# A change to a kernel

A Trainium2 kernel in Tile. Each change is traced through the code before it is run; then its result is given, and at the end why.

## The inputs

From the reference program:

~~~python
D_MODEL = 1024
BATCH = 1
SEQ = 1024
DEPTH = 1
N_MIXERS = 2
N_ATTN_LAYERS = (DEPTH + N_MIXERS - 1) // N_MIXERS
N_FOURIER_LAYERS = DEPTH // N_MIXERS
N_DIFF_HEADS = 8
DIFF_HEAD_DIM = D_MODEL // N_DIFF_HEADS // 2
DIFF_V_DIM = 2 * DIFF_HEAD_DIM
Q_BLOCK = 128
N_FOURIER_GROUPS = 4
FOURIER_GROUP_DIM = D_MODEL // N_FOURIER_GROUPS
N_EXPERT_GROUPS = 4
EXPERTS_PER_GROUP = 4
N_EXPERTS = N_EXPERT_GROUPS * EXPERTS_PER_GROUP
EXPERT_TOP_K = 2
D_EXPERT = D_MODEL // 2
N_ADA = 6
ADA_INIT_SCALE = 0.5
EPS = 1e-6
kernel_name = "hybrid_diffattn_fnet_hmoe_adaln"
_drawn_inputs = setup_inputs
def setup_inputs(seed: int = 0) -> dict:
    key = jax.random.key(seed)
    ks = jax.random.split(key, 24)
    D = D_MODEL
    def nrm(k, shape, scale):
        return jax.random.normal(k, shape, jnp.float32) * scale
    return {
        "x": nrm(ks[0], (BATCH, SEQ, D), 1.0),
        "c": nrm(ks[1], (BATCH, D), 1.0),
        "ada_w": nrm(ks[2], (DEPTH, D, N_ADA * D), ADA_INIT_SCALE * D ** -0.5),
        "ada_b": nrm(ks[3], (DEPTH, N_ADA * D), 0.02),
        "norm_mix": 1.0 + nrm(ks[4], (DEPTH, D), 0.02),
        "norm_ffn": 1.0 + nrm(ks[5], (DEPTH, D), 0.02),
        "attn_w_in": nrm(ks[6], (N_ATTN_LAYERS, D, 3 * D), D ** -0.5),
        "attn_lam_q1": nrm(ks[7], (N_ATTN_LAYERS, DIFF_HEAD_DIM), 0.1),
        "attn_lam_k1": nrm(ks[8], (N_ATTN_LAYERS, DIFF_HEAD_DIM), 0.1),
        "attn_lam_q2": nrm(ks[9], (N_ATTN_LAYERS, DIFF_HEAD_DIM), 0.1),
        "attn_lam_k2": nrm(ks[10], (N_ATTN_LAYERS, DIFF_HEAD_DIM), 0.1),
        "attn_subln": 1.0 + nrm(ks[11], (N_ATTN_LAYERS, DIFF_V_DIM), 0.02),
        "attn_w_out": nrm(ks[12], (N_ATTN_LAYERS, N_DIFF_HEADS * DIFF_V_DIM, D), (N_DIFF_HEADS * DIFF_V_DIM) ** -0.5),
        "fourier_w_in": nrm(ks[13], (N_FOURIER_LAYERS, D, D), D ** -0.5),
        "fourier_w_out": nrm(ks[14], (N_FOURIER_LAYERS, D, D), D ** -0.5),
        "router_group_w": nrm(ks[15], (DEPTH, D, N_EXPERT_GROUPS), D ** -0.5),
        "router_group_b": nrm(ks[16], (DEPTH, N_EXPERT_GROUPS), 0.01),
        "router_expert_w": nrm(ks[17], (DEPTH, D, N_EXPERT_GROUPS, EXPERTS_PER_GROUP), D ** -0.5),
        "router_expert_b": nrm(ks[18], (DEPTH, N_EXPERT_GROUPS, EXPERTS_PER_GROUP), 0.01),
        "expert_w_gate": nrm(ks[19], (DEPTH, N_EXPERTS, D, D_EXPERT), D ** -0.5),
        "expert_w_up": nrm(ks[20], (DEPTH, N_EXPERTS, D, D_EXPERT), D ** -0.5),
        "expert_w_down": nrm(ks[21], (DEPTH, N_EXPERTS, D_EXPERT, D), D_EXPERT ** -0.5),
        "norm_final": 1.0 + nrm(ks[22], (D,), 0.02),
    }
def setup_inputs(seed=0):
    import zlib
    import numpy as np
    out = dict(_drawn_inputs(seed))
    spreads = {}
    factors = {'norm_mix': 8.0,
     'norm_ffn': 5.288,
     'attn_lam_q1': 41.56,
     'attn_lam_k1': 60.744,
     'attn_lam_q2': 8.0,
     'attn_lam_k2': 8.0,
     'attn_subln': 7.882,
     'router_group_b': 8.0,
     'router_expert_b': 8.0,
     'norm_final': 8.038}
    for name, (base, spread) in spreads.items():
        noise = np.random.default_rng([zlib.crc32(name.encode()), seed]).standard_normal(out[name].shape)
        drawn = base * np.exp(spread * noise) if base else spread * noise
        out[name] = __import__('jax').numpy.asarray(drawn.astype(out[name].dtype))
    for name, factor in factors.items():
        out[name] = (out[name] * factor).astype(out[name].dtype)
    return out
~~~

## The kernel

This version passes the check below. Parts that the changes do not touch are left out, as marked.

~~~python
import concourse.bass as bass
import concourse.tile as tile
from concourse import mybir
F32 = mybir.dt.float32
F32R = mybir.dt.float32r
BF = mybir.dt.bfloat16
F16 = mybir.dt.float16
I32 = mybir.dt.int32
AF = mybir.ActivationFunctionType
OP = mybir.AluOpType
AX = mybir.AxisListType
PSUM = bass.MemoryType.PSUM
DRAM = bass.MemoryType.DRAM
P = 128
S = 1024
D = 1024
KT = D // P
TB = S // P
H = 8
DH = 64
G = 4
E = 4
NE = G * E
F = 512
EPS = 1e-6
LAM_INIT = 0.2
PAD_ROWS = P
def f(ap):
    return ap.bitcast(F32)
def build(tc, x, c, ada_w, ada_b, norm_mix, norm_ffn, w_in, lq1, lk1, lq2, lk2, subln, w_out,
          rgw, rgb, rew, reb, wg, wu, wd, norm_final, out, dbg=None):
    nc = tc.nc
    x = x.rearrange("b s d -> (b s) d")
    out = out.rearrange("b s d -> (b s) d")
    ada_w = ada_w[0]
    w_in = w_in[0].rearrange("(k p) n -> p k n", p=P)
    w_out = w_out[0].rearrange("(h p) n -> p h n", p=P)
    def bcast(row):
        return row.to_broadcast([P, row.shape[-1]])
    const = tc.alloc_tile_pool(name="const", bufs=1)
    dram = tc.alloc_tile_pool(name="dram", bufs=1, space=DRAM)
    od = dram.tile([H, P, S], F32, name="od")
# ... lines 43 to 48 stand in the diff
    onesm = const.tile([P, P], F32, name="onesm")
    epst = const.tile([P, 1], F32, name="epst")
    cols = const.tile([P, 40], F32, name="cols")
    scol = const.tile([P, KT], F32, name="scol")
    shcol = const.tile([P, KT], F32, name="shcol")
    gcol = const.tile([P, 1], F32, name="gcol")
    nlam = const.tile([P, 1], F32, name="nlam")
    L = const.tile([P, TB, 20], F32, name="L")
    hpool = tc.alloc_tile_pool(name="hT", bufs=1)
# ... lines 58 to 96 stand in the diff
    nc.scalar.activation(cond, cols[:, 0:8], AF.Exp, scale=-1.0)
    nc.vector.tensor_scalar(cond, cond, 1.0, None, op0=OP.add)
    nc.vector.reciprocal(cond, cond)
    condc = const.tile([P, KT], F32, name="condc")
    nc.vector.tensor_tensor(condc, cond, cols[:, 0:8], op=OP.mult)
    nc.vector.tensor_scalar(gcol, cols[:, 32:33], 1.0 - LAM_INIT, None, op0=OP.mult)
    lsum = st.tile([P, 2], F32, name="lsum")
    for i in range(2):
        lj = st.tile([P, DH], F32, name="lj")
        nc.vector.tensor_tensor(lj, lamv[:, 2 * i], lamv[:, 2 * i + 1], op=OP.mult)
        nc.vector.tensor_reduce(lsum[:, i:i + 1], lj, axis=AX.X, op=OP.add)
# ... lines 108 to 171 stand in the diff
        nc.scalar.activation(a[64:128, 1], pq[64:128], AF.Copy, scale=sc)
# ... lines 173 to 180 stand in the diff
        n = slice(ch * 512, (ch + 1) * 512)
        nc.scalar.copy(b[:, 0, n], pk)
        nc.vector.tensor_tensor(b[0:64, 1, n], pk[0:64], f(b[0:64, 0, n]), op=OP.subtract)
# ... lines 184 to 200 stand in the diff
        b = K[h]
# ... lines 202 to 218 stand in the diff
            r = at.tile([P, 1], F32, name="r", bufs=4)
            nc.vector.reciprocal(r, sm)
# ... lines 221 to 247 stand in the diff
            vk = slice((k % 4) * P, (k % 4) * P + P)
            nc.tensor.matmul(o, v[:, 0, vk], th[:, k], start=(k == 0), stop=False)
            nc.tensor.matmul(o, v[:, 0, vk], tl[:, k], start=False, stop=False)
# ... lines 251 to 256 stand in the diff
        nc.scalar.activation(sq, sq, AF.Exp, scale=-0.5)
# ... lines 258 to 264 stand in the diff
            a = at.tile([P, 512], F32, name="aw2", bufs=2)
            nc.sync.dma_start(a, ada_w[k * P:(k + 1) * P, c0:c0 + 512])
            if k == 0:
# ... lines 268 to 300 stand in the diff
    wpool.release()
    woH = hpool.tile([P, H, D], F32R, name="woH", tag="hH")
    woL = hpool.tile([P, H, D], F32R, name="woL", tag="hL")
    pp = tc.alloc_tile_pool(name="post", bufs=2)
    pps = tc.alloc_tile_pool(name="postp", bufs=2, space=PSUM)
    for h in range(H):
        wr = pp.tile([P, D], F32, name="wr", bufs=3)
        nc.sync.dma_start(wr, w_out[:, h])
        nc.scalar.copy(woH[:, h], wr)
        nc.vector.tensor_tensor(woL[:, h], wr, f(woH[:, h]), op=OP.subtract)
    g1b = pp.tile([P, D], F32, name="g1b", bufs=1)
    sh2b = pp.tile([P, D], F32, name="sh2b", bufs=1)
    s2b = pp.tile([P, D], F32, name="s2b", bufs=1)
    nfb = pp.tile([P, D], F32, name="nfb", bufs=1)
    nc.scalar.dma_start(g1b, bcast(modd[0:1]))
    nc.scalar.dma_start(sh2b, bcast(modd[1:2]))
    nc.scalar.dma_start(s2b, bcast(modd[2:3]))
    nc.scalar.dma_start(nfb, bcast(norm_ffn))
    nc.vector.scalar_tensor_tensor(s2b, s2b, 1.0, nfb, op0=OP.add, op1=OP.mult)
    wr20 = pp.tile([P, KT, 20], F32, name="wr20", bufs=1)
    nc.scalar.dma_start(wr20[:, :, 0:4], rgw[0].rearrange("(k p) g -> p k g", p=P))
    nc.scalar.dma_start(wr20[:, :, 4:20], rew[0].rearrange("(k p) g e -> p k (g e)", p=P))
    br20 = pp.tile([P, 20], F32, name="br20", bufs=1)
    nc.scalar.dma_start(br20[:, 0:4], bcast(rgb))
    nc.scalar.dma_start(br20[:, 4:20], bcast(reb.rearrange("b g e -> b (g e)")))
    zr = pp.tile([P, D], F32, name="zr", bufs=1)
    nc.gpsimd.memset(zr, 0.0)
    nc.scalar.dma_start(h2d[S:S + PAD_ROWS], zr)
    nc.scalar.dma_start(accd[S:S + PAD_ROWS], zr)
    for t in range(TB):
        tk = slice(t * P, (t + 1) * P)
        orw = pp.tile([P, H, P], F32, name="orw")
        nc.sync.dma_start(orw, od.rearrange("h p t -> p h t")[:, :, tk])
        xt = pp.tile([P, D], F32, name="xt")
        nc.sync.dma_start(xt, x[tk])
        oH = pp.tile([P, H, P], F32R, name="oH")
        oL = pp.tile([P, H, P], F32R, name="oL")
        nc.scalar.copy(oH, orw)
        nc.vector.tensor_tensor(oL, orw, f(oH), op=OP.subtract)
        py = pps.tile([P, D], F32, name="py")
        for h in range(H):
            for w, wt, s in ((oH, woH, 0), (oH, woL, 1), (oL, woH, 2)):
                for n in range(2):
                    nc.tensor.matmul(py[:, n * 512:(n + 1) * 512], w[:, h], wt[:, h, n * 512:(n + 1) * 512],
                                     start=(h == 0 and s == 0), stop=(h == H - 1 and s == 2))
        x1 = pp.tile([P, D], F32, name="x1")
        nc.vector.tensor_tensor(x1, py, g1b, op=OP.mult)
        nc.gpsimd.tensor_tensor(x1, x1, xt, op=OP.add)
        nc.sync.dma_start(accd[tk], x1)
        s2 = pp.tile([P, 1], F32, name="s2")
        h2 = pp.tile([P, D], F32, name="h2")
        nc.scalar.activation(h2, x1, AF.Square, accum_out=s2)
        nc.scalar.activation(s2, s2, AF.Ln, scale=1.0 / D, bias=epst)
        nc.scalar.activation(s2, s2, AF.Exp, scale=-0.5)
        nc.vector.scalar_tensor_tensor(h2, x1, s2, s2b, op0=OP.mult, op1=OP.mult)
        nc.gpsimd.tensor_tensor(h2, h2, sh2b, op=OP.add)
        nc.sync.dma_start(h2d[tk], h2)
        h2T = pp.tile([P, KT, P], F32, name="h2T")
        for kk in range(2):
            pt = pps.tile([P, 4, P], F32, name="pt")
            for i in range(4):
                k = kk * 4 + i
                nc.tensor.transpose(pt[:, i], h2[:, k * P:(k + 1) * P], ident)
            nc.scalar.copy(h2T[:, kk * 4:kk * 4 + 4], pt)
        pl = pps.tile([P, 20], F32, name="pl")
        for k in range(KT):
            nc.tensor.matmul(pl, h2T[:, k], wr20[:, k], start=(k == 0), stop=(k == KT - 1))
        nc.vector.tensor_tensor(L[:, t], pl, br20, op=OP.add)
    pps.release()
    pp.release()
    hpool.release()
    mp = tc.alloc_tile_pool(name="moe", bufs=1)
    mps = tc.alloc_tile_pool(name="moep", bufs=1, space=PSUM)
    rt = tc.alloc_tile_pool(name="route", bufs=1)
    WP = {}
    def load_piece(e, i):
        raw = mp.tile([P, 2048], F32, name="wraw", bufs=3)
        if i < 4:
            src = (wg if i % 2 == 0 else wu)[0, e].rearrange("(k p) n -> p k n", p=P)
            hf = i // 2
            nc.sync.dma_start(raw.rearrange("p (k n) -> p k n", k=KT), src[:, :, hf * 256:hf * 256 + 256])
        else:
            src = wd[0, e].rearrange("(t p) n -> p t n", p=P)
            j = (i - 4) * 2
            nc.sync.dma_start(raw.rearrange("p (t n) -> p t n", t=2), src[:, j:j + 2])
        pw = mp.tile([P, 2, 2048], F32R, name="pw", bufs=NPIECE)
        nc.scalar.copy(pw[:, 0], raw)
        nc.vector.tensor_tensor(pw[:, 1], raw, f(pw[:, 0]), op=OP.subtract)
# ... lines 389 to 401 left out
    nc.gpsimd.iota(pj, pattern=[[0, 1]], base=S, channel_multiplier=1, allow_small_or_imprecise_dtypes=True)
    njn = mp.tile([P, 1], F32, name="njn")
    nc.gpsimd.iota(njn, pattern=[[0, 1]], base=0, channel_multiplier=-1, allow_small_or_imprecise_dtypes=True)
    g2b = mp.tile([P, D], F32, name="g2b")
# ... lines 406 to 410 left out
    def onehot_max(name, src, mx):
        v.tensor_reduce(mx, src, axis=AX.X, op=OP.max)
        o = rtile(name, TB, 4)
        wm = rtile(name + "w", TB)
        v.tensor_tensor(o, src, mx[:, :, None].to_broadcast([P, TB, 4]), op=OP.is_equal)
        v.tensor_tensor(o, o, prib, op=OP.mult)
# ... lines 417 to 424 left out
    v.tensor_tensor(ge, gl, gmax[:, :, None].to_broadcast([P, TB, 4]), op=OP.subtract)
    nc.scalar.activation(ge, ge, AF.Exp)
    gw = rtile("gw", TB)
    v.tensor_reduce(gw, ge, axis=AX.X, op=OP.add)
# ... lines 429 to 431 left out
    v.tensor_tensor(t16, el, oGb, op=OP.mult)
    es = rtile("es", TB, E)
    v.tensor_reduce(es, t16.rearrange("p t g e -> p t e g"), axis=AX.X, op=OP.add)
    m1 = rtile("m1", TB)
    o1 = onehot_max("o1", es, m1)
    lim = rtile("lim", TB, E)
    v.tensor_scalar(lim, o1, 0.5, -3.0e38, op0=OP.subtract, op1=OP.mult)
    v.tensor_tensor(es, es, lim, op=OP.min)
    m2 = rtile("m2", TB)
    o2 = onehot_max("o2", es, m2)
    d2 = rtile("d2", TB)
    v.tensor_tensor(d2, m2, m1, op=OP.subtract)
    nc.scalar.activation(d2, d2, AF.Exp)
    w1 = rtile("w1", TB)
    v.tensor_scalar(w1, d2, 1.0, None, op0=OP.add)
    v.reciprocal(w1, w1)
    v.tensor_tensor(w1, w1, gw, op=OP.mult)
    v.tensor_tensor(d2, d2, w1, op=OP.mult)
    ew = rtile("ew", TB, E)
    t4 = rtile("t4", TB, E)
    v.tensor_tensor(ew, o1, w1[:, :, None].to_broadcast([P, TB, E]), op=OP.mult)
    v.tensor_tensor(t4, o2, d2[:, :, None].to_broadcast([P, TB, E]), op=OP.mult)
    v.tensor_tensor(ew, ew, t4, op=OP.add)
    v.tensor_tensor(t4, o1, o2, op=OP.add)
    gates = rtile("gates", TB, G, E)
    v.tensor_tensor(gates, oGb, ew[:, :, None, :].to_broadcast([P, TB, G, E]), op=OP.mult)
    mk = rtile("mk", TB, G, E)
    v.tensor_tensor(mk, oGb, t4[:, :, None, :].to_broadcast([P, TB, G, E]), op=OP.mult)
# ... lines 460 to 467 left out
    v.scalar_tensor_tensor(pos1, ppos, 1.0, mk.rearrange("p t g e -> p t (g e)"), op0=OP.add, op1=OP.mult)
# ... lines 469 to 479 left out
    nc.gpsimd.iota(ti2, pattern=[[P, TB], [0, NE]], base=-S, channel_multiplier=0,
# ... lines 481 to 484 left out
    for i in range(3):
        v.tensor_copy(aux[:, :, :, 3 + i], gr)
        if i < 2:
            v.tensor_tensor(gr, gr, aux[:, :, :, 3 + i], op=OP.subtract)
    rt.release()
    def slots(e, nb, base=None):
        oh = mp.tile([P, TB, 2 * P], BF, name="oh")
        n = nb * P
        for t in range(TB):
            pc = pos1[:, t, e:e + 1]
            if base is None:
                v.tensor_scalar(oh[:, t, :n], io1[:, :n], pc, None, op0=OP.is_equal)
            else:
                v.tensor_scalar(oh[:, t, :n], io1[:, :n], base, pc, op0=OP.add, op1=OP.is_equal)
        pi = mps.tile([P, 2, 6], F32, name="idx")
        for b in range(nb):
# ... lines 501 to 503 left out
        v.tensor_copy(ax[:, :nb], pi[:, :nb])
        tt = mp.tile([P, 2, 4], F32, name="tt", bufs=3)
        idx = mp.tile([P, 2], I32, name="ix", bufs=3)
        v.tensor_scalar(tt[:, :nb, 0], ax[:, :nb, 2], njn, pj, op0=OP.mult, op1=OP.add)
        v.tensor_tensor(tt[:, :nb, 1], ax[:, :nb, 0], ax[:, :nb, 1], op=OP.add)
        v.tensor_tensor(idx[:, :nb], tt[:, :nb, 0], tt[:, :nb, 1], op=OP.add)
        v.tensor_tensor(tt[:, :nb, 2], ax[:, :nb, 3], ax[:, :nb, 4], op=OP.add)
        v.tensor_tensor(tt[:, :nb, 3], tt[:, :nb, 2], ax[:, :nb, 5], op=OP.add)
        return idx, tt
    def gather(idx, b, tag):
        xg = mp.tile([P, D], F32, name=tag)
        nc.gpsimd.indirect_dma_start(out=xg, out_offset=None, in_=h2d,
                                     in_offset=bass.IndirectOffsetOnAxis(ap=idx[:, b:b + 1], axis=0))
        return xg
    def block(e, xg, idx, tt, b):
        XT = mp.tile([P, 2, KT, P], F32R, name="XT")
        for kk in range(2):
            pt = mps.tile([P, 4, P], F32, name="tp", bufs=2)
            for i in range(4):
                k = kk * 4 + i
                nc.tensor.transpose(pt[:, i], xg[:, k * P:(k + 1) * P], ident)
            r = slice(kk * 4, kk * 4 + 4)
            nc.scalar.copy(XT[:, 0, r], pt)
            v.tensor_tensor(XT[:, 1, r], pt, f(XT[:, 0, r]), op=OP.subtract)
        py = mps.tile([P, D], F32, name="py")
        for hf in range(2):
            pg = mps.tile([P, 2, 256], F32, name="gu", bufs=2)
            wv = [WP[e, 2 * hf + i].rearrange("p s (k n) -> p s k n", k=KT) for i in range(2)]
            for k in range(KT):
                for xi, wi in ((0, 0), (0, 1), (1, 0)):
                    for i in range(2):
                        nc.tensor.matmul(pg[:, i], XT[:, xi, k], wv[i][:, wi, k],
                                         start=(k == 0 and xi == 0 and wi == 0 and i == 0),
                                         stop=(k == KT - 1 and xi == 1 and i == 1), skip_group_check=True)
            sl = mp.tile([P, 256], F32, name="sl", bufs=2)
            nc.scalar.activation(sl, pg[:, 0], AF.Silu)
            v.scalar_tensor_tensor(sl, sl, tt[:, b, 3:4], pg[:, 1], op0=OP.mult, op1=OP.mult)
            ph = mps.tile([P, 2, P], F32, name="tp", bufs=2)
            for i in range(2):
                nc.tensor.transpose(ph[:, i], sl[:, i * P:(i + 1) * P], ident)
            hT = mp.tile([P, 2, 2, P], F32R, name="hid", bufs=2)
            nc.scalar.copy(hT[:, 0], ph)
            v.tensor_tensor(hT[:, 1], ph, f(hT[:, 0]), op=OP.subtract)
            wv = WP[e, 4 + hf].rearrange("p s (t n) -> p s t n", t=2)
            for i in range(2):
                for xi, wi in ((0, 0), (0, 1), (1, 0)):
                    for n in range(2):
                        ns = slice(n * 512, (n + 1) * 512)
                        nc.tensor.matmul(py[:, ns], hT[:, xi, i], wv[:, wi, i, ns],
                                         start=(hf == 0 and i == 0 and xi == 0 and wi == 0),
                                         stop=(hf == 1 and i == 1 and xi == 1))
        yo = mp.tile([P, D], F32, name="yo", bufs=2)
        v.tensor_tensor(yo, py, g2b, op=OP.mult)
        nc.gpsimd.indirect_dma_start(out=accd, out_offset=bass.IndirectOffsetOnAxis(ap=idx[:, b:b + 1], axis=0),
                                     in_=yo, in_offset=None, compute_op=OP.add)
    for i in range(6):
        load_piece(0, i)
    nxt = slots(0, 2)
    xg0, xg1 = gather(nxt[0], 0, "xa"), gather(nxt[0], 1, "xb")
    bs = mp.tile([P, 1], F32, name="bs")
    for e in range(NE):
        idx, tt = nxt
        block(e, xg0, idx, tt, 0)
        cur1 = xg1
        if e + 1 < NE:
            nxt = slots(e + 1, 2)
            xg0 = gather(nxt[0], 0, "xa")
        n = nc.values_load(cnt[0:1, e:e + 1], min_val=0, max_val=S)
        with tc.If(n > P):
            block(e, cur1, idx, tt, 1)
            with tc.If(n > 2 * P):
                v.memset(bs, float(2 * P))
                with tc.For_i(2 * P, n, P):
                    ix, tx = slots(e, 1, base=bs)
                    xc = gather(ix, 0, "xc")
                    block(e, xc, ix, tx, 0)
                    v.tensor_scalar(bs, bs, float(P), None, op0=OP.add)
        if e + 1 < NE:
            xg1 = gather(nxt[0], 1, "xb")
            for i in range(6):
                load_piece(e + 1, i)
    mps.release()
    mp.release()
    fp = tc.alloc_tile_pool(name="fin", bufs=3)
    nfin = fp.tile([P, D], F32, name="nfin", bufs=1)
    nc.scalar.dma_start(nfin, bcast(norm_final.rearrange("(b n) -> b n", b=1)))
    for t in range(TB):
        xa = fp.tile([P, D], F32, name="xa")
        nc.sync.dma_start(xa, accd[t * P:(t + 1) * P])
        jk = fp.tile([P, D], F32, name="jk")
        s3 = fp.tile([P, 1], F32, name="s3")
        nc.scalar.activation(jk, xa, AF.Square, accum_out=s3)
        nc.scalar.activation(s3, s3, AF.Ln, scale=1.0 / D, bias=epst)
# ... lines 597 to 602 stand in the diff
_INS = ["x", "c", "ada_w", "ada_b", "norm_mix", "norm_ffn", "attn_w_in", "attn_lam_q1", "attn_lam_k1",
        "attn_lam_q2", "attn_lam_k2", "attn_subln", "attn_w_out", "router_group_w", "router_group_b",
        "router_expert_w", "router_expert_b", "expert_w_gate", "expert_w_up", "expert_w_down", "norm_final"]
def kernel(**inputs):
    import numpy as np
    import concourse.bacc as bacc
    from concourse.bass_utils import run_bass_kernel_spmd
    nc = bacc.Bacc("TRN2", target_bir_lowering=False, num_devices=1)
    arrays, args = {}, []
    for name in _INS:
        a = np.ascontiguousarray(inputs[name])
        arrays["in_" + name] = a
        args.append(nc.dram_tensor("in_" + name, a.shape, mybir.dt.from_np(a.dtype), kind="ExternalInput").ap())
    o = nc.dram_tensor("out_0", (1, S, D), F32, kind="ExternalOutput").ap()
    with tile.TileContext(nc) as tc:
        build(tc, *args, o)
    r = run_bass_kernel_spmd(nc, [arrays], core_ids=[0])
    return r.results[0]["out_0"]
~~~

## The check

Each version is built for the chip and then run in the instruction-level simulator with its race detector on. The run must end, and the outputs must be finite and agree with the reference within bounds. A version can fail by a data race, a semaphore race, a deadlock, NaN or inf, wrong values, a read of memory that it has not written, or a refusal by the build. The simulator fills memory that was never written with NaN and refuses most reads of bytes that still belong to an earlier tile. Tile gives a tile its slot at its first write; tiles of one tag take their slots in the order in which the code first writes them, while other ready work may be reordered; a deadlock over slots is found when the kernel is built.

## Change 1, to the kernel above

~~~diff
--- before.py
+++ after.py
@@ -43,6 +43,8 @@
     h2d = dram.tile([S + PAD_ROWS, D], F32, name="h2d")
     accd = dram.tile([S + PAD_ROWS, D], F32, name="accd")
     modd = dram.tile([4, D], F32, name="modd")
+    pe_order = tc.manual_schedule(engines={mybir.EngineType.PE})
+    pe_order.__enter__()
     nc.scalar.preload_act_table_set("natural_log_exp_and_others")
     ident = const.tile([P, P], F32, name="ident")
     ones = const.tile([P, P], F32, name="ones")
@@ -58,39 +60,68 @@
     hH = hpool.tile([P, KT, S], F32R, name="hH", tag="hH")
     hL = hpool.tile([P, KT, S], F32R, name="hL", tag="hL")
     wpool = tc.alloc_tile_pool(name="w", bufs=2)
+    WB = 2
     negd_pool = tc.alloc_tile_pool(name="negd", bufs=1)
     negd = negd_pool.tile([P, 1920], F16, name="negd")
+    ps = tc.alloc_tile_pool(name="ps", bufs=1, space=PSUM)
     st = tc.alloc_tile_pool(name="start", bufs=1)
-    stp = tc.alloc_tile_pool(name="startp", bufs=1, space=PSUM)
+    def ps_s():
+        return ps.tile([P, S], F32, name="S", bufs=2)
+    def ps_mm():
+        return ps.tile([P, 512], F32, name="mm", bufs=2)
+    def ps_tp():
+        return ps.tile([P, 4, P], F32, name="tp")
+    def ps_av():
+        return ps.tile([P, 512], F32, name="av")
     rows = st.tile([40, P], F32, name="rows")
     nc.sync.dma_start(rows[0:8], c.rearrange("b (k p) -> (b k) p", p=P))
     nc.sync.dma_start(rows[8:16], norm_mix.rearrange("b (k p) -> (b k) p", p=P))
     nc.sync.dma_start(rows[16:32], ada_b[:, 0:2 * D].rearrange("b (k p) -> (b k) p", p=P))
     nc.sync.dma_start(rows[32:33], subln)
-    xs = st.tile([P, TB, D], F32, name="xs")
-    xv = x.rearrange("(t p) d -> p t d", p=P)
-    aw = {}
-    for k in range(KT):
-        aw[k] = st.tile([P, 2 * D], F32, name="aw", bufs=3)
-        nc.sync.dma_start(aw[k], ada_w[k * P:(k + 1) * P, 0:2 * D])
-        if k % 2 == 1:
-            t = k - 1
-            nc.sync.dma_start(xs[:, t:t + 2], xv[:, t:t + 2])
     lamv = st.tile([P, 4, DH], F32, name="lamv")
     for i, a in enumerate((lq1, lk1, lq2, lk2)):
         nc.scalar.dma_start(lamv[:, i], bcast(a))
-    xT = st.tile([P, KT, S], F32, name="xT")
-    dist = xT.rearrange("p k s -> p (k s)")[:, 0:1920]
-    dneg = xT.rearrange("p k s -> p (k s)")[:, 2048:2048 + 1920]
+    xs = st.tile([P, TB, D], F32, name="xs")
+    xv = x.rearrange("(t p) d -> p t d", p=P)
+    for t in range(0, TB, 2):
+        nc.sync.dma_start(xs[:, t:t + 2], xv[:, t:t + 2])
+    NQ = 4
+    QC = D // NQ
+    KQ = KT // NQ
+    adv = ada_w.rearrange("(k p) n -> p k n", p=P)
+    aw = {}
+    def load_aw(qt):
+        aw[qt] = st.tile([P, KT, 2, QC], F32, name="aw", bufs=2)
+        for j in range(2):
+            nc.sync.dma_start(aw[qt][:, :, j], adv[:, :, j * D + qt * QC:j * D + qt * QC + QC])
+    load_aw(0)
+    Q, K, V = {}, {}, {}
+    WS = {}
+    def load_split(h, m, lo=None):
+        raw = wpool.tile([P, KT, P], F32, name="wraw", bufs=2)
+        n0 = m * D + h * P
+        nc.sync.dma_start(raw, w_in[:, :, n0:n0 + P])
+        wh = wpool.tile([P, KT, P], F32R, name="wh", bufs=WB)
+        wl = wpool.tile([P, KT, P], F32R, name="wl", bufs=WB)
+        nc.scalar.copy(wh, raw)
+        (lo or nc.gpsimd).tensor_tensor(wl, raw, f(wh), op=OP.subtract)
+        WS[h, m] = (wh, wl)
+    for m in (1, 0):
+        load_split(0, m, nc.vector)
+    load_aw(1)
+    load_split(0, 2, nc.vector)
+    for qt in range(2, NQ):
+        load_aw(qt)
+    dist = st.tile([P, 1920], F32, name="dist")
     nc.gpsimd.iota(dist, pattern=[[-1, 1920]], base=896, channel_multiplier=1,
                    allow_small_or_imprecise_dtypes=True)
     nc.gpsimd.memset(ones, 1.0)
     nc.gpsimd.memset(onesm, 1.0 / P)
     nc.gpsimd.memset(epst, EPS)
     nc.vector.tensor_scalar(ident, dist[:, 896:896 + P], 0.0, None, op0=OP.is_equal)
-    nc.vector.tensor_scalar(dneg, dist, -1.0, None, op0=OP.mult)
-    nc.vector.tensor_tensor(negd, dist, dneg, op=OP.min)
-    pc = stp.tile([P, 40], F32, name="pc")
+    nc.scalar.activation(dist, dist, AF.Abs)
+    nc.gpsimd.tensor_scalar(negd, dist, -1.0, None, op0=OP.mult)
+    pc = ps_tp().rearrange("p a b -> p (a b)")
     nc.tensor.transpose(pc[:, 0:33], rows[0:33], ident[0:33, 0:33])
     nc.vector.tensor_copy(cols[:, 0:33], pc[:, 0:33])
     cond = st.tile([P, KT], F32, name="cond")
@@ -108,64 +139,72 @@
     nc.scalar.activation(lsum, lsum, AF.Exp)
     nc.vector.tensor_tensor(nlam, lsum[:, 1:2], lsum[:, 0:1], op=OP.subtract)
     nc.vector.tensor_scalar(nlam, nlam, LAM_INIT, None, op0=OP.subtract)
-    macc = st.tile([P, 2 * D], F32, name="macc")
-    for k in range(KT):
-        if k == 0:
-            nc.vector.tensor_scalar(macc, aw[k], condc[:, 0:1], None, op0=OP.mult)
-        else:
-            nc.vector.scalar_tensor_tensor(macc, aw[k], condc[:, k:k + 1], macc, op0=OP.mult, op1=OP.add)
+    xT = st.tile([P, KT, S], F32, name="xT")
     ss = st.tile([P, TB], F32, name="ss")
+    rst = st.tile([P, TB], F32, name="rst")
     for t in range(TB):
         junk = st.tile([P, D], F32, name="junk")
         nc.scalar.activation(junk, xs[:, t], AF.Square, accum_out=ss[:, t:t + 1])
-    rst = st.tile([P, TB], F32, name="rst")
-    nc.scalar.activation(rst, ss, AF.Ln, scale=1.0 / D, bias=epst)
-    nc.scalar.activation(rst, rst, AF.Exp, scale=-0.5)
-    for t in range(TB):
-        nc.gpsimd.tensor_scalar(xs[:, t], xs[:, t], rst[:, t:t + 1], None, op0=OP.mult)
-    for th in range(2):
+        if t % 2 == 1:
+            r = slice(t - 1, t + 1)
+            nc.scalar.activation(rst[:, r], ss[:, r], AF.Ln, scale=1.0 / D, bias=epst)
+            nc.scalar.activation(rst[:, r], rst[:, r], AF.Exp, scale=-0.5)
+            for u in (t - 1, t):
+                nc.gpsimd.tensor_scalar(xs[:, u], xs[:, u], rst[:, u:u + 1], None, op0=OP.mult)
+    for th in range(4):
         for k in range(KT):
-            pt = stp.tile([P, 4, P], F32, name="pt", bufs=4)
-            for t in range(4):
-                nc.tensor.transpose(pt[:, t], xs[:, th * 4 + t, k * P:(k + 1) * P], ident)
-            dst = xT[:, k, th * 512:(th + 1) * 512].rearrange("p (t q) -> p t q", q=P)
-            nc.scalar.copy(dst, pt)
-    pm = stp.tile([P, 16], F32, name="pm")
-    for j in range(16):
-        nc.tensor.matmul(pm[:, j:j + 1], macc[:, j * P:(j + 1) * P], ones[:, 0:1], start=True, stop=True)
-    nc.vector.tensor_tensor(shcol, pm[:, 0:8], cols[:, 16:24], op=OP.add)
-    nc.vector.tensor_tensor(scol, pm[:, 8:16], cols[:, 24:32], op=OP.add)
-    nc.vector.scalar_tensor_tensor(scol, scol, 1.0, cols[:, 8:16], op0=OP.add, op1=OP.mult)
-    for k in range(KT):
-        nc.scalar.activation(hH[:, k], xT[:, k], AF.Identity, scale=scol[:, k:k + 1], bias=shcol[:, k:k + 1])
-        nc.vector.tensor_scalar(xT[:, k], xT[:, k], scol[:, k:k + 1], shcol[:, k:k + 1], op0=OP.mult, op1=OP.add)
-        nc.vector.tensor_tensor(hL[:, k], xT[:, k], f(hH[:, k]), op=OP.subtract)
-    stp.release()
+            if k % 2 == 0:
+                pt = (ps_tp() if (k // 2) % 2 == 0 else ps_av().rearrange("p (a b) -> p a b", b=P))
+            for t in range(2):
+                nc.tensor.transpose(pt[:, (k % 2) * 2 + t], xs[:, th * 2 + t, k * P:(k + 1) * P], ident)
+            if k % 2 == 1:
+                dst = xT[:, k - 1:k + 1, th * 256:(th + 1) * 256].rearrange("p k (t q) -> p k t q", q=P)
+                src = pt.rearrange("p (k t) q -> p k t q", k=2)
+                if (k // 2) % 2 == 0:
+                    nc.scalar.copy(dst, src)
+                else:
+                    nc.vector.tensor_copy(dst, src)
+    chains = {}
+    def mod_quarter(qt):
+        macc = st.tile([P, 2, QC], F32, name="macc", bufs=2)
+        for k in range(KT):
+            if k == 0:
+                nc.vector.tensor_scalar(macc, aw[qt][:, k], condc[:, 0:1], None, op0=OP.mult)
+            else:
+                nc.vector.scalar_tensor_tensor(macc, aw[qt][:, k], condc[:, k:k + 1], macc, op0=OP.mult, op1=OP.add)
+        pm = ps_av()
+        for j in range(2):
+            for i in range(KQ):
+                nc.tensor.matmul(pm[:, j * KQ + i:j * KQ + i + 1], macc[:, j, i * P:(i + 1) * P], ones[:, 0:1],
+                                 start=True, stop=True)
+        r = slice(qt * KQ, (qt + 1) * KQ)
+        nc.vector.tensor_tensor(shcol[:, r], pm[:, 0:KQ], cols[:, 16 + qt * KQ:16 + (qt + 1) * KQ], op=OP.add)
+        nc.vector.tensor_tensor(scol[:, r], pm[:, KQ:2 * KQ], cols[:, 24 + qt * KQ:24 + (qt + 1) * KQ], op=OP.add)
+        nc.vector.scalar_tensor_tensor(scol[:, r], scol[:, r], 1.0, cols[:, 8 + qt * KQ:8 + (qt + 1) * KQ],
+                                       op0=OP.add, op1=OP.mult)
+        for k in range(qt * KQ, (qt + 1) * KQ):
+            nc.scalar.activation(hH[:, k], xT[:, k], AF.Identity, scale=scol[:, k:k + 1], bias=shcol[:, k:k + 1])
+            nc.gpsimd.tensor_scalar(xT[:, k], xT[:, k], scol[:, k:k + 1], shcol[:, k:k + 1], op0=OP.mult, op1=OP.add)
+            nc.vector.tensor_tensor(hL[:, k], xT[:, k], f(hH[:, k]), op=OP.subtract)
+    def chain_mm(pq, h, m, ch, k):
+        wh, wl = WS[h, m]
+        n = slice(ch * 512, (ch + 1) * 512)
+        for i, (w, t) in enumerate(((wh, hH), (wh, hL), (wl, hH))):
+            nc.tensor.matmul(pq, w[:, k], t[:, k, n], start=(k == 0 and i == 0), stop=(k == KT - 1 and i == 2))
+            yield
+    for qt in range(NQ):
+        mod_quarter(qt)
+        if qt == 0:
+            qp, vp = ps_s(), ps_s()
+            chains = {(1, 0): ps_mm(), (1, 1): ps_mm(), (0, 0): qp[:, 0:512], (0, 1): qp[:, 512:1024],
+                      (2, 0): vp[:, 0:512], (2, 1): vp[:, 512:1024]}
+        for k in range(qt * KQ, (qt + 1) * KQ):
+            for (m, ch), pq in chains.items():
+                for _ in chain_mm(pq, 0, m, ch, k):
+                    pass
     st.release()
-    at = tc.alloc_tile_pool(name="attn", bufs=1)
-    ps = tc.alloc_tile_pool(name="ps", bufs=1, space=PSUM)
-    Q, K, V = {}, {}, {}
-    WS = {}
-    def load_split(h, m):
-        raw = wpool.tile([P, KT, P], F32, name="wraw", bufs=2)
-        n0 = m * D + h * P
-        nc.sync.dma_start(raw, w_in[:, :, n0:n0 + P])
-        wh = wpool.tile([P, KT, P], F32R, name="wh", bufs=2)
-        wl = wpool.tile([P, KT, P], F32R, name="wl", bufs=2)
-        nc.scalar.copy(wh, raw)
-        nc.gpsimd.tensor_tensor(wl, raw, f(wh), op=OP.subtract)
-        WS[h, m] = (wh, wl)
-    def proj(h, m, ch):
-        wh, wl = WS[h, m]
-        pq = ps.tile([P, 512], F32, name="mm", bufs=2)
-        n = slice(ch * 512, (ch + 1) * 512)
-        for k in range(KT):
-            nc.tensor.matmul(pq, wh[:, k], hH[:, k, n], start=(k == 0), stop=False)
-            nc.tensor.matmul(pq, wh[:, k], hL[:, k, n], start=False, stop=False)
-            nc.tensor.matmul(pq, wl[:, k], hH[:, k, n], start=False, stop=(k == KT - 1))
-        return pq
-    def proj_q(h, ch):
-        pq = proj(h, 0, ch)
+    at = tc.alloc_tile_pool(name="attn", bufs=1, reuse_waits="tile")
+    def evac_q(h, ch, pq):
         sc = DH ** -0.5 * 2.0 ** (h + 1)
         a = at.tile([P, 2, 512], F32R, name="Q", bufs=3)
         nc.scalar.activation(a[0:64, 0], pq[0:64], AF.Copy, scale=sc)
@@ -173,8 +212,7 @@
         nc.vector.scalar_tensor_tensor(a[64:128, 0], pq[0:64], sc, f(a[0:64, 0]), op0=OP.mult, op1=OP.subtract)
         nc.vector.scalar_tensor_tensor(a[0:64, 1], pq[64:128], sc, f(a[64:128, 1]), op0=OP.mult, op1=OP.subtract)
         Q[h, ch] = a
-    def proj_k(h, ch):
-        pk = proj(h, 1, ch)
+    def evac_k(h, ch, pk):
         if ch == 0:
             K[h] = at.tile([P, 3, S], F32R, name="K", bufs=2)
         b = K[h]
@@ -184,17 +222,56 @@
         nc.vector.tensor_tensor(b[64:128, 2, n], pk[64:128], f(b[64:128, 0, n]), op=OP.subtract)
         nc.gpsimd.tensor_copy(b[64:128, 1, n], f(b[0:64, 0, n]))
         nc.gpsimd.tensor_copy(b[0:64, 2, n], f(b[64:128, 0, n]))
-    def proj_v(h, ch):
-        pv = proj(h, 2, ch)
+    def evac_v(h, ch, pv):
         vt = at.tile([P, 512], F32, name="vt")
         nc.scalar.copy(vt, pv)
-        pt = ps.tile([P, 512], F32, name="mm", bufs=2)
+        return vt
+    def finish_v(h, ch, vt):
+        pt = ps_mm()
         for i in range(4):
             nc.tensor.transpose(pt[:, i * P:(i + 1) * P], vt[:, i * P:(i + 1) * P], ident)
+            yield
         v = at.tile([P, 2, 512], F32R, name="V", bufs=4)
         nc.scalar.copy(v[:, 0], pt)
         nc.vector.tensor_tensor(v[:, 1], pt, f(v[:, 0]), op=OP.subtract)
         V[h, ch] = v
+    def mm_gen(h, m, ch):
+        if ch == 0:
+            load_split(h, m)
+        pq = ps_mm()
+        for k in range(KT):
+            yield from chain_mm(pq, h, m, ch, k)
+        return pq
+    def qkv_gen(h):
+        for ch in range(2):
+            pq = yield from mm_gen(h, 1, ch)
+            evac_k(h, ch, pq)
+        for ch in range(2):
+            pq = yield from mm_gen(h, 0, ch)
+            evac_q(h, ch, pq)
+        vt = []
+        pq = yield from mm_gen(h, 2, 0)
+        vt = evac_v(h, 0, pq)
+        pq = ps_mm()
+        for k in range(KT):
+            if k == 4:
+                yield from finish_v(h, 0, vt)
+            yield from chain_mm(pq, h, 2, 1, k)
+        vt = evac_v(h, 1, pq)
+        for _ in range(6):
+            yield None
+        yield from finish_v(h, 1, vt)
+    fill_q = []
+    def fill(n):
+        while n > 0 and fill_q:
+            try:
+                next(fill_q[0])
+                n -= 1
+            except StopIteration:
+                fill_q.pop(0)
+    def drain():
+        while fill_q:
+            fill(1000)
     def qk(h, qb):
         ch, qo = divmod(qb, 4)
         a = Q[h, ch]
@@ -202,17 +279,21 @@
         q = slice(qo * P, (qo + 1) * P)
         slope = 2.0 ** -(h + 1)
         es, rs = [], []
+        sps = [ps_s(), ps_s()]
         for m in range(2):
-            sp = ps.tile([P, S], F32, name="S", bufs=2)
-            lo, hi = (0, 64) if m == 0 else (64, 128)
             for kc in range(2):
                 n = slice(kc * 512, (kc + 1) * 512)
-                nc.tensor.matmul(sp[:, n], a[:, m, q], b[:, 1 + m, n], start=True, stop=False)
-                nc.tensor.matmul(sp[:, n], a[lo:hi, m, q], b[lo:hi, 0, n], start=False, stop=True)
+                nc.tensor.matmul(sps[m][:, n], a[:, m, q], b[:, 1 + m, n], start=True, stop=False)
+        for kc in range(2):
+            for m in range(2):
+                n = slice(kc * 512, (kc + 1) * 512)
+                r = slice(64 * m, 64 * m + 64)
+                nc.tensor.matmul(sps[m][:, n], a[r, m, q], b[r, 0, n], start=False, stop=True)
+        for m in range(2):
             e = at.tile([P, S], F32, name="E", bufs=4)
             mn = at.tile([P, 1], F32, name="mn", bufs=4)
             w0 = 896 - P * qb
-            nc.vector.tensor_tensor_reduce(out=e, in0=sp, in1=negd[:, w0:w0 + S], op0=OP.add, op1=OP.min,
+            nc.vector.tensor_tensor_reduce(out=e, in0=sps[m], in1=negd[:, w0:w0 + S], op0=OP.add, op1=OP.min,
                                            scale=-slope, scalar=3.0e38, accum_out=mn)
             sm = at.tile([P, 1], F32, name="sm", bufs=4)
             nc.scalar.activation(e, e, AF.Exp, bias=mn, scale=-1.0, accum_out=sm)
@@ -221,27 +302,28 @@
             es.append(e)
             rs.append(r)
         r2 = at.tile([P, 1], F32, name="r2", bufs=4)
+        nc.gpsimd.tensor_scalar(es[0], es[0], rs[0], None, op0=OP.mult)
         nc.vector.tensor_tensor(r2, rs[1], nlam, op=OP.mult)
-        nc.gpsimd.tensor_scalar(es[0], es[0], rs[0], None, op0=OP.mult)
         nc.vector.scalar_tensor_tensor(es[0], es[1], r2, es[0], op0=OP.mult, op1=OP.add)
         return es[0]
     AT = {}
-    def tr(h, qb, a):
+    def tr(h, qb, a, nf):
         if qb % 2 == 0:
             AT[h, qb // 2] = (at.tile([P, KT, 256], F32R, name="aH", bufs=2),
                               at.tile([P, KT, 256], F32R, name="aL", bufs=2))
         th, tl = AT[h, qb // 2]
         q = slice((qb % 2) * P, (qb % 2) * P + P)
         for kk in range(2):
-            pt = ps.tile([P, 4, P], F32, name="tp", bufs=1)
+            pt = ps_tp()
             for i in range(4):
                 k = kk * 4 + i
                 nc.tensor.transpose(pt[:, i], a[:, k * P:(k + 1) * P], ident)
             nc.scalar.copy(th[:, kk * 4:kk * 4 + 4, q], pt)
             nc.vector.tensor_tensor(tl[:, kk * 4:kk * 4 + 4, q], pt, f(th[:, kk * 4:kk * 4 + 4, q]), op=OP.subtract)
+            fill(nf)
     def av(h, qp):
         th, tl = AT[h, qp]
-        po = ps.tile([P, 512], F32, name="av")
+        po = ps_av()
         o = po[:, 0:256]
         for k in range(KT):
             v = V[h, k // 4]
@@ -251,6 +333,7 @@
             nc.tensor.matmul(o, v[:, 1, vk], th[:, k], start=False, stop=(k == KT - 1))
         sq = at.tile([P, 256], F32, name="sq", bufs=2)
         nc.scalar.activation(sq, o, AF.Square)
+        fill(6)
         ms = po[:, 256:512]
         nc.tensor.matmul(ms, onesm, sq, start=True, stop=True)
         nc.scalar.activation(sq, ms, AF.Ln, bias=epst)
@@ -258,7 +341,7 @@
         on = at.tile([P, 256], F32, name="on", bufs=2)
         nc.vector.scalar_tensor_tensor(on, o, gcol, sq, op0=OP.mult, op1=OP.mult)
         nc.sync.dma_start(od[h, :, qp * 256:(qp + 1) * 256], on)
-    def mod_piece(j):
+    def mod_sum(j):
         c0 = 2 * D + j * 512
         acc = at.tile([P, 512], F32, name="macc2")
         for k in range(KT):
@@ -268,33 +351,59 @@
                 nc.vector.tensor_scalar(acc, a, condc[:, 0:1], None, op0=OP.mult)
             else:
                 nc.vector.scalar_tensor_tensor(acc, a, condc[:, k:k + 1], acc, op0=OP.mult, op1=OP.add)
-        pr = ps.tile([P, 512], F32, name="mm", bufs=2)
-        nc.tensor.matmul(pr, ones, acc, start=True, stop=True)
         bb = at.tile([1, 512], F32, name="bb", tag="aw2", bufs=2)
         nc.sync.dma_start(bb, ada_b[:, c0:c0 + 512])
+        return acc, bb
+    def mod_row(j, acc, bb):
+        pr = ps_mm()
+        nc.tensor.matmul(pr, ones, acc, start=True, stop=True)
         nc.vector.tensor_tensor(bb, pr[0:1], bb, op=OP.add)
         nc.sync.dma_start(modd[j // 2:j // 2 + 1, (j % 2) * 512:(j % 2) * 512 + 512], bb)
-    steps = [(proj_k, 1, 0), (proj_k, 1, 1), (proj_v, 2, 0), (proj_v, 2, 1), (proj_q, 0, 0), (proj_q, 0, 1)]
-    for i, (fn, m, ch) in enumerate(steps):
-        if ch == 0:
-            load_split(0, m)
-        fn(0, ch)
-    for h in range(H):
-        prev = None
-        for qb in range(8):
-            a = qk(h, qb)
-            if h + 1 < H and qb < 6:
-                fn, m, ch = steps[qb]
-                if ch == 0:
-                    load_split(h + 1, m)
-                fn(h + 1, ch)
-            tr(h, qb, a)
-            if qb % 2 == 1:
-                av(h, qb // 2)
-        if h < 7:
-            mod_piece(h)
-            if h == 6:
-                mod_piece(7)
+        yield
+    evac_k(0, 0, chains[1, 0])
+    evac_k(0, 1, chains[1, 1])
+    evac_q(0, 0, chains[0, 0])
+    evac_q(0, 1, chains[0, 1])
+    v0 = evac_v(0, 0, chains[2, 0])
+    for _ in finish_v(0, 0, v0):
+        pass
+    v0 = evac_v(0, 1, chains[2, 1])
+    for _ in finish_v(0, 1, v0):
+        pass
+    seq = [(h, qb) for h in range(H) for qb in range(8)]
+    A = {}
+    A[seq[0]] = qk(*seq[0])
+    mods = {}
+    pend = None
+    post = None
+    for i, (h, qb) in enumerate(seq):
+        if qb == 0:
+            drain()
+            if h + 1 < H:
+                fill_q.append(qkv_gen(h + 1))
+                mods[h] = mod_sum(h)
+                if h == 6:
+                    mods[7] = None
+        if qb == 6 and h + 1 < H:
+            fill_q.append(mod_row(h, *mods[h]))
+        fill(4)
+        if qb == 7 and h + 1 < H:
+            drain()
+        if i + 1 < len(seq):
+            A[seq[i + 1]] = qk(*seq[i + 1])
+        if h == 0 and qb == 0:
+            fill(8)
+        if pend:
+            av(*pend)
+            pend = None
+        fill(4)
+        tr(h, qb, A[h, qb], 3)
+        if qb % 2 == 1:
+            pend = (h, qb // 2)
+    m7 = mod_sum(7)
+    av(*pend)
+    for _ in mod_row(7, *m7):
+        pass
     at.release()
     ps.release()
     negd_pool.release()
@@ -597,6 +706,7 @@
         nc.scalar.activation(s3, s3, AF.Exp, scale=-0.5)
         v.scalar_tensor_tensor(jk, xa, s3, nfin, op0=OP.mult, op1=OP.mult)
         nc.scalar.dma_start(out[t * P:(t + 1) * P], jk)
+    pe_order.__exit__(None, None, None)
     fp.release()
     dram.release()
     const.release()
~~~

### Trace

1. The diff, hunk by hunk.
 - `pe_order = tc.manual_schedule(engines={mybir.EngineType.PE})` is entered before the constants and left at the end of `build`.
 - `WB = 2` is added. `ps` opens early with tags `S` (2 × 2 banks), `mm` (2), `tp` (1) and `av` (1).
 - Loads are reordered. `aw` becomes [P, 8, 2, 256] with `bufs=2`. `load_split` moves into the start phase and runs for (0,1), (0,0) and (0,2).
 - `dist` gets its own tile, and `negd` is made by Abs and a gpsimd multiply by -1. `pc` uses `tp`.
 - The norm runs per pair of blocks, the transposes in four groups through `tp` and `av`, and the modulation in quarters. Six projection chains are interleaved with the quarters.
 - Projections become generators (`mm_gen`, `qkv_gen`), with `fill` and `drain`.
 - `qk` reorders its matmuls and allocates both `S` tiles first. `tr` and `av` call `fill`.
 - `mod_piece` splits into `mod_sum` and `mod_row`. The main loop looks one `qk` ahead, and `av` is delayed by one block.

2. PSUM space. 4 + 2 + 1 + 1 = 8 banks of 2 KiB, exactly the partition's 16 KiB. `stp` is gone, so nothing else is open with `ps`.

3. SBUF in the start phase, bytes per partition, small tiles rounded up to 32.
 - const: `ident`, `ones` and `onesm` 1536; `cols` 160; `scol`, `shcol` and `condc` 96; `epst`, `gcol` and `nlam` 96; `L` 640. Sum 2528.
 - `hH` and `hL`: 65536. `w`: `wraw`, `wh` and `wl` at 2 × 4096 each, 24576. `negd`: 3840.
 - start: `rows` 512, `lamv` 1024, `xs` 32768, `aw` 32768, `dist` 7680, `cond`, `lsum`, `ss` and `rst` 128, `lj` 256, `xT` 32768, `junk` 4096, `macc` 4096. Sum 116096.
 - Total 212576. The Trainium skill's SBUF page gives 224 KiB less 16 KiB of scratch, about 208 KiB = 212992. It fits by only a few hundred bytes. A third pair of `wh`/`wl` would add 8192 and would not fit.

4. Modulation values. `aw[qt][:, k]` is [P, 2, 256], matching `macc`. Its rows k·128+p meet `condc[:, k]`. For qt=0, `pm` columns 0..1 are shift and 2..3 scale, added to `cols` 16..17 and 24..25. For qt=3 they meet `cols` 22..23 and 30..31. Norm columns are 8..9 and 14..15. The indices agree. Each `pm` column is a single `start=True` matmul, and clearing bits leaves neighbouring data intact.

5. `negd`. `dist[p, j] = 896 + p - j`, so `ident` is 1 at j = 896 + p. It is read before the in-place Abs, a write-after-read that the tile history tracks. The ScalarE page puts abs in every table set, so the preloaded set serves. Magnitudes reach 1023, exact in F16.

6. Transposes. At th=0, k=0 and 1 fill `pt[:, 0:4]` as (k, t), and the copy goes to `xT[:, 0:2, 0:256]` in the same order. k=2 and 3 use `av`. At th=3 the columns are 768..1023. All of `xT` is written before quarter 0 reads `xT[:, 0]` and `xT[:, 1]`.

7. Weights of head 0: how many `wh` tiles live at once? `for m in (1, 0): load_split(0, m, nc.vector)` writes wh(0,1) into one slot and wh(0,0) into the other. Then `load_split(0, 2, nc.vector)` runs `wh = wpool.tile(..., bufs=WB)` with WB = 2, and its first write is `nc.scalar.copy(wh, raw)`. It needs the slot of wh(0,1). `wl` has the same count. `wraw` has two slots too, but each is released after its split, so it does not block.

8. When is wh(0,1) released? Its last readers are chains (1,0) and (1,1). The loop is `for qt in range(NQ)`, with `for k in range(qt * KQ, (qt + 1) * KQ)` and all of `chains.items()` inside. On the first trip, qt=0 and k=0, PE gets 3 matmuls for each of (1,0), (1,1), (0,0), (0,1), then (2,0) and (2,1). The middle trip, qt=2, takes k=4 and 5. The last, qt=3, takes k=6 and 7. The last read of wh(0,1) is therefore at k=7, while the first read of wh(0,2) is at k=0.

9. Could PE run the (1,·) chains through k=7 first? In a free schedule it might: `vp` is a separate `S` tile, and quarters 1 to 3 need no result of chain (2,·). Here, though, `manual_schedule(engines={PE})` surrounds all of this, and nothing leaves it before the end of `build`. With PE in written order, matmul (2,0) at k=0 waits for the copy into wh(0,2). That copy waits for the slot of wh(0,1), and the slot waits for matmuls (1,0) and (1,1) at k=7, which stand behind (2,0) at k=0 on PE. The cycle is closed.

10. Does another line break it? `WB` is assigned once and never raised. `WS` holds all three pairs, and `chain_mm` unpacks `WS[h, m]` on each call. `reuse_waits="tile"` applies only to `at`. No extra slot or copy appears. The suspicion becomes a finding.

11. `aw`, for comparison: load_aw(2) waits for quarter 0's `macc` reads. These depend on `condc` and loaded data and not on the stuck matmul. `aw` adds no cycle, yet quarter 1's `pm` matmuls sit behind the stuck PE instruction.

12. Attention slots. `Q` has 3: Q[h+1,1] follows 96 filler yields, about block 5 or 6, while Q[h,0] is last read by `qk(h,3)`, issued in block 2. `E` has 4: two blocks of 2, and `tr(i)` is written before `qk(i+2)`. `V` has 4: V[h+2,0] follows the delayed `av(h,3)`. In the `mm` tag, `finish_v(h,0)` reuses the evacuated ch-0 slot while the ch-1 chain holds the other. All stay within their counts.

13. `mod_sum(h)` holds `macc2` and one `aw2` slot until `mod_row`, queued at qb=6 and drained at qb=7, before the next `mod_sum`. The last pair, `m7`, starts after head 6's row is out. In `av`, `ms` starts a new group in the bank of `o` only after `o` has stopped, so its data survives.

14. Weighing. Indices, PSUM and SBUF close, the latter narrowly. What remains is three live pairs in two slots under a fixed PE order, on every schedule that keeps that order. The forecast is a slot deadlock in the start phase, at the load of head 0's V weights, reported by the build before anything is simulated. The remaining doubt is how strictly `manual_schedule` holds PE to the written order.

Verdict before the run: it deadlocks (chance of passing: 6 in 100).

### Result

The version deadlocked.

~~~text
DeadlockException: Deadlock detected!
Tile wh_130 (needed by I-132, InstTensorCopy from kernel.py::106) is waiting for a slot of tag 'wh' (without tag= or offset=, a tile's tag is its name) of pool 'w' (bufs=2); all of that tag's slots are held by wh_115, wh_121.
Tile wraw_853 (needed by I-854, InstDMACopy from kernel.py::103) is waiting for a slot of tag 'wraw' (without tag= or offset=, a tile's tag is its name) of pool 'w' (bufs=2); all of that tag's slots are held by wraw_128, wraw_639.
Tile macc_480 (needed by I-481, InstTensorScalarPtr from kernel.py::172) is waiting for a slot of tag 'macc' (without tag= or offset=, a tile's tag is its name) of pool 'start' (bufs=2); all of that tag's slots are held by macc_362, macc_421.
If the tiles on a line above must be live at the same time, raise bufs= for their tag or give some of them another tag.
  line 727, in kernel: with tile.TileContext(nc) as tc:
~~~

## Trying a fix

Steps 7 to 9 found this: `wh_130` is head 0's V weight, and `wh_115` and `wh_121` are its K and Q weights. `macc_480` queues behind the stuck PE order, as likely does `wraw_853`. V's chains must follow the K chains; a third pair does not fit.

~~~diff
--- before.py
+++ after.py
@@ -201,6 +201,12 @@
         for k in range(qt * KQ, (qt + 1) * KQ):
             for (m, ch), pq in chains.items():
+                if m == 2:
+                    continue
                 for _ in chain_mm(pq, 0, m, ch, k):
                     pass
+    for ch in range(2):
+        for k in range(KT):
+            for _ in chain_mm(chains[2, ch], 0, 2, ch, k):
+                pass
     st.release()
     at = tc.alloc_tile_pool(name="attn", bufs=1, reuse_waits="tile")
~~~

The K and Q chains now end at k=7 without reading V's weights. Their slots free, `wh_130` is written, and the V chains follow on PE. Each `wh` and `wl` tag then needs only two slots; SBUF stays at 212576 bytes and PSUM at 8 banks. Later heads already run their projections one after another. The remaining risk is a fault hidden in the attention pipeline or in the dynamic loop under fixed PE order. Chance of passing: 85 in 100.

The patched version passed the check.

The run confirms the order: with V's chains after all of `mod_quarter`, the build finds no deadlock and the check passes, though not on a chip. It cures the fault and gives up interleaving V with the quarters. "V's chains must follow the K chains" is too strong: by the count, a V pair in `st`, released before attention, would also serve if close to 8192 bytes were freed there. What the try only called likely for `wraw_853` fits the run: the patch leaves `wraw` at two slots, and that wait is gone too.

## Why change 1 failed

The build reports a deadlock when every slot of a tag is held by tiles whose release depends on the waiting tile's first write. Interleaving over `k` makes all three weight pairs live at once, and `manual_schedule` on PE rules out finishing K's chains first. Before the change, `proj` finished each matrix before a third was needed, and PE had no fixed order.

On a chip. The build stops while the instructions are being ordered, so no program exists and nothing reaches a chip.

The trace in hindsight. The forecast was right, by the right cause; steps 7 to 9 decided it.

Step 7 is false in "each is released after its split, so it does not block": the split of the third `wraw` never finishes, and the message shows `wraw_128` holding a slot while `wraw_853` waits. That is a consequence, not the cause.

Step 3 recounts to 212576, and step 11's blocked `pm` matmuls agree with the `macc` line. The doubt in step 14 about how strictly `manual_schedule` binds PE is settled as far as the failing build shows: no reordering rescued it. The patched version moved V's chains in the written order, kept `manual_schedule` on PE and passed.

To carry over. When accumulation chains that ran one after another are interleaved over k under a fixed PE order, count the weight tiles live from the first k to the last and compare that with `bufs` of their tag.
